# A change to a kernel

A Trainium2 kernel in Tile. Each change is traced through the code before it is run; then its result is given, and at the end why.

## The inputs

From the reference program:

~~~python
D_MODEL = 1024
BATCH = 1
SEQ = 1024
DEPTH = 1
F32 = jnp.float32
GRID_W = 64
CTX_LEN = 256
CHUNK = 64
EPS = 1e-6
MASK_LOG = -1e4
F_FLOOR = 1e-6
HG_HEADS = 4
HG_DK = 128
HG_DV = 128
HG_FDIM = HG_HEADS * HG_DK
HG_WIDTH = HG_HEADS * HG_DV
GLA_HEADS = 4
GLA_DK = 64
GLA_DV = 128
GLA_KEY = GLA_HEADS * GLA_DK
GLA_WIDTH = GLA_HEADS * GLA_DV
GLA_LOWRANK = 16
GLA_NORMALIZER = 16.0
GDN_HEADS = 8
GDN_DK = 128
GDN_DV = 128
GDN_KEY = GDN_HEADS * GDN_DK
GDN_WIDTH = GDN_HEADS * GDN_DV
CONV_K = 3
D_MIX = HG_WIDTH + GLA_WIDTH + GDN_WIDTH
IN_LAYOUT = (
    ("hg_q", HG_FDIM), ("hg_f", 2 * HG_FDIM), ("hg_i", HG_WIDTH), ("hg_gate", HG_WIDTH),
    ("gla_q", GLA_KEY), ("gla_k", GLA_KEY), ("gla_v", GLA_WIDTH), ("gla_gk", 2 * GLA_LOWRANK),
    ("gla_gate", GLA_WIDTH),
    ("gdn_qkv", 2 * GDN_KEY + GDN_WIDTH), ("gdn_a", 2 * GDN_HEADS), ("gdn_b", 2 * GDN_HEADS),
    ("gdn_gate", GDN_WIDTH),
)
IN_SIZES = tuple(size for _, size in IN_LAYOUT)
def setup_inputs(seed: int = 0) -> dict:
    key = jax.random.key(seed)
    ks = jax.random.split(key, 17)
    nrm = lambda k, shape, s: s * jax.random.normal(k, shape, F32)
    dt = jnp.exp(jax.random.uniform(ks[15], (DEPTH, 2, GDN_HEADS), F32,
                                    math.log(1e-3), math.log(1e-1)))
    return {
        "x": nrm(ks[0], (BATCH, SEQ, D_MODEL), 1.0),
        "c": nrm(ks[1], (BATCH, D_MODEL), 1.0),
        "ctx": nrm(ks[2], (BATCH, CTX_LEN, D_MODEL), 1.0),
        "c_ctx": nrm(ks[3], (D_MODEL,), 1.0),
        "w_ada": nrm(ks[4], (DEPTH, D_MODEL, 3 * D_MODEL), 0.5 * D_MODEL ** -0.5),
        "b_ada": nrm(ks[5], (DEPTH, 3 * D_MODEL), 0.02),
        "norm_pre": 1.0 + nrm(ks[6], (DEPTH, D_MODEL), 0.02),
        "norm_post": 1.0 + nrm(ks[7], (DEPTH, D_MODEL), 0.02),
        "w_in": nrm(ks[8], (DEPTH, D_MODEL, N_IN), D_MODEL ** -0.5),
        "hg_lb_logits": nrm(ks[9], (DEPTH, 2, HG_FDIM), 0.5),
        "gla_w_gk2": nrm(ks[10], (DEPTH, 2, GLA_LOWRANK, GLA_KEY), GLA_LOWRANK ** -0.5),
        "gla_b_gk2": nrm(ks[11], (DEPTH, 2, GLA_KEY), 0.1),
        "gdn_conv_w": nrm(ks[12], (DEPTH, CONV_K, 2 * GDN_KEY + GDN_WIDTH), CONV_K ** -0.5),
        "gdn_a_log": jnp.log(jax.random.uniform(ks[13], (DEPTH, 2, GDN_HEADS), F32, 1.0, 16.0)),
        "gdn_dt_bias": jnp.log(jnp.expm1(dt)),
        "out_norm_w": 1.0 + nrm(ks[14], (DEPTH, D_MIX), 0.02),
        "w_out": nrm(ks[16], (DEPTH, D_MIX, D_MODEL), D_MIX ** -0.5),
    }
def setup_inputs(seed=0):
    import zlib
    import numpy as np
    out = dict(_drawn_inputs(seed))
    spreads = {}
    factors = {'ctx': 4.004,
     'c_ctx': 6.455,
     'norm_pre': 6.141,
     'norm_post': 8.0,
     'gla_b_gk2': 8.0,
     'out_norm_w': 8.0}
    for name, (base, spread) in spreads.items():
        noise = np.random.default_rng([zlib.crc32(name.encode()), seed]).standard_normal(out[name].shape)
        drawn = base * np.exp(spread * noise) if base else spread * noise
        out[name] = __import__('jax').numpy.asarray(drawn.astype(out[name].dtype))
    for name, factor in factors.items():
        out[name] = (out[name] * factor).astype(out[name].dtype)
    return out
~~~

## The kernel

This version passes the check below. Parts that the changes do not touch are left out, as marked.

~~~python
from contextlib import ExitStack
import concourse.bass as bass
import concourse.tile as tile
from concourse import mybir
from concourse._compat import with_exitstack
F32 = mybir.dt.float32
F32R = mybir.dt.float32r
BF16 = mybir.dt.bfloat16
U8 = mybir.dt.uint8
AF = mybir.ActivationFunctionType
ALU = mybir.AluOpType
AX = mybir.AxisListType
PSUM = bass.MemoryType.PSUM
DRAM = bass.MemoryType.DRAM
EPS = 1e-6
F_FLOOR = 1e-6
D = 1024
KB = 8
NL = 1024
NC = 256
NT = NL + NC
CL = NL // 128
CT = NT // 128
# ... lines 24 to 28 left out
ORDER = ([8, 9] + list(range(8)), [9, 8] + list(range(7, -1, -1)))
def ap(base, off, dims):
    return bass.AP(base.tensor, base.offset + off, [list(base.ap[0])] + [list(d) for d in dims])
@with_exitstack
def trunk_kernel(ctx: ExitStack, tc: tile.TileContext, x, c, ctxt, c_ctx, w_ada, b_ada, norm_pre,
                 norm_post, w_in, hg_lb_logits, gla_w_gk2, gla_b_gk2, gdn_conv_w, gdn_a_log,
                 gdn_dt_bias, out_norm_w, w_out, k_f32, out, dbg=None):
# ... lines 36 to 40 left out
    V, S, G, T = nc.vector, nc.scalar, nc.gpsimd, nc.tensor
    def pool(es, name, bufs=1, side="right", space=None):
        kw = dict(name=name, bufs=bufs)
        if space is None:
            kw.update(side=side, reuse_waits="tile")
        else:
            kw.update(space=space)
        return es.enter_context(tc.tile_pool(**kw))
    hps, gps = ExitStack(), ExitStack()
    hp = pool(hps, "hp", side="left")
# ... lines 51 to 57 stand in the diff
    dramu = pool(ctx, "dramu", 1, space=DRAM)
    def bank(shape, dt=F32):
        return mm.tile(shape, dt, tag="mm", name="mmt")
    kf = cst.tile([128, 129], F32, name="kf")
# ... lines 62 to 75 stand in the diff
    pc = cst.tile([128, 140], F32, name="pc")
    modA = cst.tile([128, KB, 2], F32, name="modA")
    modB = cst.tile([128, KB, 2], F32, name="modB")
    cond = cst.tile([128, KB, 2], F32, name="cond")
# ... lines 80 to 94 left out
        V.tensor_tensor(s, dst, dst, op=ALU.mult)
        V.tensor_tensor(s, s, src, op=ALU.mult)
        V.tensor_scalar(s, s, -0.5, 1.5, op0=ALU.mult, op1=ALU.add)
        V.tensor_tensor(dst, dst, s, op=ALU.mult)
    def load_w(cols, n, nk=KB):
        parts = []
        hk = 512 // n if n >= 128 else 4
        for j in range(KB // hk):
            whi = wp.tile([128, hk, n], F32R, tag="whi", name="whi")
            wlo = wp.tile([128, hk, n], F32R, tag="wlo", name="wlo")
            whb = wp.tile([128, hk, n], BF16, tag="whb", name="whb")
            wr = wp.tile([128, hk, n], F32, tag="wr", name="wr", bufs=2)
            o = 0
            for (c0, m) in cols:
                nc.sync.dma_start(out=wr[:, :, o:o + m],
                                  in_=w_in[0, j * hk * 128:(j + 1) * hk * 128, c0:c0 + m].rearrange("(k p) n -> p k n", p=128))
# ... lines 111 to 117 stand in the diff
        ps = pj.tile([n, nt], F32, tag="pj", name="pjt")
        for k in range(KB):
            T.matmul(ps, w[k][0], hT[:, k, t0:t0 + nt], start=(k == 0), stop=False)
            T.matmul(ps, w[k][2], hL[:, k, t0:t0 + nt], start=False, stop=False)
            T.matmul(ps, w[k][1], hT[:, k, t0:t0 + nt], start=False, stop=(k == KB - 1))
        return ps
    def proj_tm(w, n, t0):
        ps = pj.tile([128, n], F32, tag="pj", name="pjt")
# ... lines 126 to 130 left out
    tp = pool(ctx, "tp", 2)
    with ExitStack() as es:
# ... lines 133 to 144 left out
        pt = bank([128, 140])
# ... lines 146 to 149 left out
        S.activation(ct, c_c, AF.Tanh, scale=0.5)
        V.tensor_scalar(ct, ct, 0.5, 0.5, op0=ALU.mult, op1=ALU.add)
# ... lines 152 to 164 left out
        def norm_rows(t0, n):
            i0, i1 = t0 // 128, (t0 + n) // 128
            for i in range(i0, i1):
                jk = ep.tile([128, D], BF16, tag="jk", name="jk", bufs=1)
                S.activation(jk, xts[i], AF.Square, accum_out=ssx[:, i:i + 1])
            V.tensor_scalar(ssx[:, i0:i1], ssx[:, i0:i1], 1.0 / D, EPS, op0=ALU.mult, op1=ALU.add)
            rsqrt(ep, rx[:, i0:i1], ssx[:, i0:i1], i1 - i0, "xr%d" % i0)
            for i in range(i0, i1):
# ... lines 173 to 179 stand in the diff
            for k in range(KB):
                wa = ew.tile([128, D], F32, tag="wa", name="wa", bufs=6)
                nc.sync.dma_start(out=wa, in_=w_ada[0, k * 128:(k + 1) * 128, half * D:(half + 1) * D])
                wah = ew.tile([128, D], F32R, tag="wah", name="wah", bufs=3)
                wal = ew.tile([128, D], F32R, tag="wal", name="wal", bufs=3)
                S.copy(wah, wa)
# ... lines 186 to 202 left out
        V.scalar_tensor_tensor(modA, modA, 1.0, npb, op0=ALU.add, op1=ALU.mult)
# ... lines 204 to 207 left out
        for (t0, n) in SEGS:
            s = 0 if t0 < NL else 1
            if t0 == 0:
                norm_rows(*SEGS[1])
# ... lines 212 to 218 stand in the diff
                hf = ep.tile([128, 512], F32, tag="hf", name="hf", bufs=4)
                S.activation(hf[:, 0:n], px[:, 0:n // 128, :].rearrange("p a b -> p (a b)"), AF.Identity,
                             scale=modA[:, k, s:s + 1], bias=modB[:, k, s:s + 1])
                V.tensor_copy(hT[:, k, t0:t0 + n], hf[:, 0:n])
                (G if k % 3 == 2 else V).tensor_tensor(hL[:, k, t0:t0 + n], hf[:, 0:n],
                                                       hT[:, k, t0:t0 + n].bitcast(F32), op=ALU.subtract)
    def merge(*streams):
        live = [[t0, j, g, n[0] if n else -1, None] for j, (t0, g, *n) in enumerate(streams)]
        now = 0
        while live:
# ... lines 229 to 232 left out
            now = max(now, e[0])
# ... lines 234 to 247 left out
    def gate_proj(goff, sg):
        w = load_w([(goff, 128)], 128)
        for (t0, n) in LSEGS:
            ps = proj_cm(w, 128, t0, n)
            th = tp.tile([128, 512], F32, tag="th", name="th")
# ... lines 253 to 266 left out
    def gate_back(hidx):
        sg = []
        for g in range(2):
            t = tp.tile([128, 512], F32, tag="sg", name="sg")
# ... lines 271 to 276 stand in the diff
            if qT is not None:
                s2 = tp.tile([128, 512], F32, tag="th", name="s2")
                S.activation(s2, qT[:, 512 * g:512 * g + 512], AF.Square, scale=128.0 * EPS ** 0.5)
            S.activation(sq, Ops[g], AF.Square)
            V.scalar_tensor_tensor(sg[g], Ops[g], onwh[:, hidx:hidx + 1], sg[g], op0=ALU.mult, op1=ALU.mult)
            nc.gpsimd.dma_start(out=u_dram[hidx, :, 512 * g:512 * g + 512], in_=sg[g])
# ... lines 283 to 299 stand in the diff
    abias = gp.tile([128, CT, 16], F32, name="abias")
    beta = gp.tile([128, CT, 16], F32, name="beta")
# ... lines 302 to 329 stand in the diff
        for i in range(CT):
            T.transpose(pt[:, i, :], abT[:, i * 128:(i + 1) * 128], ident[0:32, 0:32])
        nc.scalar.dma_start(out=dtb[:, 0, :], in_=gdn_dt_bias.rearrange("o d h -> o (d h)").broadcast_to([128, 16]))
        nc.scalar.dma_start(out=dtb[:, 1, :], in_=gdn_a_log.rearrange("o d h -> o (d h)").broadcast_to([128, 16]))
        ea = dtb[:, 1, :]
        S.activation(ea, ea, AF.Exp)
# ... lines 336 to 338 left out
        V.tensor_scalar(beta, beta, 0.5, 0.5, op0=ALU.mult, op1=ALU.add)
        V.scalar_tensor_tensor(y, Z, -1.0, Z, op0=ALU.mult, op1=ALU.max)
        S.activation(y, y, AF.Exp, scale=-1.0)
        V.tensor_scalar(z1, y, 2.0, None, op0=ALU.add)
        V.reciprocal(z1, z1)
        V.tensor_tensor(z1, z1, y, op=ALU.mult)
        V.tensor_tensor(z2, z1, z1, op=ALU.mult)
# ... lines 346 to 348 left out
        V.scalar_tensor_tensor(y, y, 1.0, z1, op0=ALU.add, op1=ALU.mult)
        V.tensor_scalar(Z, Z, 0.0, None, op0=ALU.max)
        V.scalar_tensor_tensor(Z, y, 2.0, Z, op0=ALU.mult, op1=ALU.add)
        V.scalar_tensor_tensor(g, Z[:, :, 0:16], -1.0, ea[:, None, :].broadcast_to([128, CT, 16]),
                               op0=ALU.mult, op1=ALU.mult)
        pb = bank([128, CT, 16])
# ... lines 355 to 358 left out
        T.matmul(pb2, ones.broadcast_to([128, 128]), g, start=True, stop=True)
        S.activation(dend, pb2, AF.Exp)
        V.tensor_tensor(kgs, pb2, bcol, op=ALU.subtract)
# ... lines 362 to 366 left out
        V.scalar_tensor_tensor(neb[:, :, 0:8], eb[:, :, 0:8], -1.0, beta[:, :, 0:8], op0=ALU.mult, op1=ALU.mult)
        V.tensor_scalar(neb[:, :, 8:16], eb[:, :, 8:16], -1.0, None, op0=ALU.mult)
        for j, src in enumerate((bcol, eb)):
            V.tensor_copy(spl[:, :, 0, :], src)
            V.tensor_tensor(rem, src, spl[:, :, 0, :], op=ALU.subtract)
            V.tensor_copy(spl[:, :, 1, :], rem)
# ... lines 373 to 382 stand in the diff
        yv = tp.tile([128, 512], F32, tag="yv", name="yv")[:, 0:n]
        S.activation(yv, ps, AF.Copy, scale=conv_c[:, 1, blk:blk + 1])
        y3 = yv.rearrange("p (r l) -> p r l", l=L)
        p3 = ps.rearrange("p (r l) -> p r l", l=L)
# ... lines 387 to 390 left out
        th = tp.tile([128, 512], F32, tag="th", name="th")[:, 0:n]
        S.activation(th, yv, AF.Tanh, scale=0.5)
        dst = yv if dst is None else dst
# ... lines 394 to 400 stand in the diff
        rr = td2.tile([128, CT], F32, tag="rr", name="rr")
        ss = td2.tile([128, CT], F32, tag="ss", name="ss")
        w = load_w([(O_DK + 128 * h, 128)], 128) if h else w_first[1]
        for (t0, n) in SEGS:
# ... lines 405 to 414 stand in the diff
        G.tensor_tensor(sc[:, 0, :], ss, rr, op=ALU.mult)
        G.tensor_scalar(sc[:, 0, :], sc[:, 0, :], 0.5, None, op0=ALU.mult)
        G.tensor_tensor(sc[:, 1, :], rr, rr, op=ALU.mult)
        for d in range(2):
            G.tensor_tensor(sc[:, 2 + d, :], sc[:, 1, :], beta[:, :, 8 * d + h], op=ALU.mult)
        G.tensor_tensor(sc[:, 4, :], sc[:, 1, :], neb[:, :, h], op=ALU.mult)
        yield 2.0
    def delta_qv(h, st):
        VQ = big_tile([128, NT + NL], "VQ")
        vtok = VQ[:, 0:NT].rearrange("p (c k) -> p c k", k=128)
        qT = VQ[:, NT:NT + NL]
        w = load_w([(O_DV + 128 * h, 128)], 128)
        for (t0, n) in SEGS:
            raw = conv_silu(w, 16 + h, t0, n)
            pt = bank([128, 4, 128])
# ... lines 430 to 432 left out
            V.tensor_tensor(vtok[:, c0:c0 + nc_, :], pt[:, 0:nc_, :],
                            st["sc"][:, 0, c0:c0 + nc_].unsqueeze(2).broadcast_to([128, nc_, 128]), op=ALU.mult)
            yield 1.2e-2 * n
        w = load_w([(O_DQ + 128 * h, 128)], 128)
        for (t0, n) in LSEGS:
            conv_silu(w, h, t0, n, qT[:, t0:t0 + n])
            yield 1.2e-2 * n
# ... lines 440 to 446 stand in the diff
            for d in range(2):
                row_bcast(br[:, d, :], h, d, 0, i, False, d == 1)
            ksl = kh[:, i * 128:(i + 1) * 128]
            T.matmul(br[:, 2, :], ksl, ksl, start=True, stop=True)
# ... lines 451 to 464 stand in the diff
        tf = dram.tile([4, CT, 2, 32, 32], F32, tag="tf", name="tf")
        tn = dram.tile([4, CT, 2, 32, 32], F32, tag="tn", name="tn")
        UU = big_tile([104, 2, 32, 32], "UU", 1)
# ... lines 468 to 478 left out
        def store(dst, d, src):
            nc.sync.dma_start(out=dst[:, :, d].rearrange("q c i j -> (q c) i j"), in_=src[64 * d:64 * d + 40])
        store(tf, 1, U)
        store(tn, 0, U)
        V.tensor_copy(U2, U.rearrange("p a b -> p b a"))
        store(tf, 0, U2)
# ... lines 485 to 511 stand in the diff
            pz = bank([128, 5, 32])
# ... lines 513 to 541 stand in the diff
        V.tensor_copy(TF[64:128, :, 1, 0:64], pz[64:128])
        yield 4.0
# ... lines 544 to 625 stand in the diff
                prep(step + 1)
            chain(step)
            if step >= 1 and step < CT - 1:
                pgen(step + 1)
# ... lines 630 to 632 left out
            if step == 3:
                yield need(("finish", h - 1))
                for g in range(2):
                    Ops.append(po.tile([128, 512], F32, tag="po", name="po"))
# ... lines 637 to 644 left out
    def need(*keys):
        return lambda: all(h < 0 or (n, h) in done for n, h in keys)
    st = [{} for _ in range(8)]
# ... lines 648 to 658 left out
    def delta_finish():
        for h in range(8):
            yield need(("gate", h))
            yield from finish(8 + h, st[h]["Ops"], st[h]["sg"], st[h]["qT"])
            done.add(("finish", h))
# ... lines 664 to 670 stand in the diff
            if j >= 1 and j < 9:
                yield need(("finish", j - 3))
                yield from delta_qv(j - 1, st[j - 1])
# ... lines 674 to 698 left out
    hx = pool(hxs, "hx", 2)
# ... lines 700 to 705 left out
    V.tensor_tensor(lw, lb_c, lb_c, op=ALU.subtract)
    S.activation(lw, lw, AF.Exp)
    V.reciprocal(lr, lw)
    V.tensor_tensor(lw, lw, lr, op=ALU.mult)
    V.tensor_tensor(lw, lw, lw, op=ALU.subtract)
    V.tensor_scalar(lbB, lw, -0.5, 0.5, op0=ALU.mult, op1=ALU.add)
    V.tensor_tensor(lbA, lw, lbB, op=ALU.add)
    def linear_scan(st):
        q, Fd, K, heads = (st[n] for n in ("q", "Fd", "K", "heads"))
# ... lines 715 to 720 left out
        for n, (p0, pk, _, _) in enumerate(heads):
            for g in range(2):
                pa = bank([128, 4, 128])
# ... lines 724 to 729 left out
        for lev in range(7):
# ... lines 731 to 735 left out
            for n, (p0, pk, _, _) in enumerate(heads):
                for g in range(2):
                    pa = bank([128, 4, 128])
# ... lines 739 to 748 left out
            kv = ap(K, m, [[2 * m, nbt], [NT - m, 2], [1, m]])
            V.tensor_tensor(kv, kv, ap(Fd, 0, [[2 * m, nbt], [NT + m, 2], [0, m]]), op=ALU.mult)
            fl = ap(Fd, 0, [[NT, 2], [2 * m, nbt]])
            V.tensor_tensor(fl, fl, ap(Fd, m, [[NT, 2], [2 * m, nbt]]), op=ALU.mult)
            yield 4.5 + 1.5 * (nh - 1)
# ... lines 754 to 767 stand in the diff
                keys(step + 1)
# ... lines 769 to 775 stand in the diff
                if step:
                    V.scalar_tensor_tensor(Sn, Sx[d], Fd[:, d, i * 128:i * 128 + 1], pn, op0=ALU.mult, op1=ALU.add)
                else:
                    V.tensor_copy(Sn, pn)
                Sx[d] = Sn
            yield 2.5
        for n, (p0, pk, vt, hidx) in enumerate(heads):
# ... lines 783 to 785 left out
            for g in range(2):
                o = po.tile([128, 512], F32, tag="po", name="po")
                for j in range(4):
                    i = 4 * g + j
                    js = slice(j * 128, j * 128 + 128)
# ... lines 791 to 801 left out
    def v_pair(off, par):
        w = load_w([(off, 256)], 256)
        vt = hxp[par].tile([128, CT, 256], F32, tag="vp", name="vp")
        for i in range(CT):
            ps = proj_tm(w, 256, i * 128)
# ... lines 807 to 812 left out
    def hg_proj(h, st, prev):
# ... lines 814 to 819 left out
        K = hxp[h % 2].tile([128, 2, NT], F32, tag="K", name="K")
        for d in range(2):
# ... lines 822 to 824 left out
            for (t0, n) in SEGS:
                ps = proj_cm(w, 128, t0, n)
                th = tp.tile([128, 512], F32, tag="th", name="th")
# ... lines 828 to 834 left out
        for (t0, n) in LSEGS:
            ps = proj_cm(w, 128, t0, n)
            th = tp.tile([128, 512], F32, tag="th", name="th")
            xs = tp.tile([128, 512], F32, tag="yv", name="xs")
            S.activation(th, ps, AF.Tanh, scale=0.5)
            S.activation(xs, ps, AF.Copy, scale=0.5 * 128 ** -0.5)
            V.scalar_tensor_tensor(q[:, t0:t0 + n], th, 1.0, xs, op0=ALU.add, op1=ALU.mult)
# ... lines 842 to 864 stand in the diff
                    S.activation(es, es, AF.Exp, scale=-1.0)
                    yield 4.0e-3 * n
        gk = decays()
        for i, t in enumerate(pair_steps(O_GV + 256 * p, p, st)):
# ... lines 869 to 874 left out
        S.activation(K, K, AF.Ln, bias=1.0)
        for e in range(2):
            V.scalar_tensor_tensor(Fd[:, e], Fd[:, e], 0.0, K[:, e], op0=ALU.min, op1=ALU.subtract)
        S.activation(Fd, Fd, AF.Exp, scale=1.0 / 16)
        w = load_w([(O_GK + 128 * p, 128)], 128)
        for (t0, n) in SEGS:
            ps = proj_cm(w, 128, t0, n)
# ... lines 882 to 886 left out
        for (t0, n) in LSEGS:
            ps = proj_cm(w, 128, t0, n)
            S.activation(q[:, t0:t0 + n], ps, AF.Copy, scale=64 ** -0.5)
            yield 1.1e-2 * n
        st.update(q=q, Fd=Fd, K=K,
                  heads=[(64 * n, 64, vt[:, :, 128 * n:128 * n + 128], 4 + 2 * p + n)
                         for n in range(2)])
    st = [{} for _ in range(6)]
# ... lines 895 to 943 left out
    def out_tiles(gs, W, before):
        tiles = [(g, i) for g in gs for i in range(CL)]
        N = len(tiles)
        ld, sp = {}, {}
        for k in range(-2, N):
# ... lines 949 to 959 left out
            for nh in range(2):
                ns = slice(512 * nh, 512 * nh + 512)
                ps = pj.tile([128, 512], F32, tag="pj", name="pjt")
# ... lines 963 to 994 left out
    def last_proj():
        yield from lin_proj(5)
        hps.close()
        f1 = late["f1"] = pool(ctx, "f1", side="left")
        fw = late["fw"] = pool(ctx, "fw", 6, side="left")
        W[0] = load_wo(f1, fw, groups[0])
# ... lines 1001 to 1017 stand in the diff
        row_scales(f1, 0, 4, EPS)
    merge((0, linear_scan(st[4])), (0, last_proj()), *fin)
    hxe.close()
    f1, fw, ng = late["f1"], late["fw"], late["ng"]
    f2 = pool(ctx, "f2", side="left")
# ... lines 1023 to 1029 left out
    tiles = out_tiles((0, 1, 2, 3), W, {(1, 0): [next_wo(2)], (2, 0): [next_wo(3)]})
# ... lines 1031 to 1054 left out
def kernel(**inputs):
# ... lines 1056 to 1063 left out
    for name, a in [(n, inputs[n]) for n in _INS] + [("k_f32", kf)]:
        a = _np.ascontiguousarray(a)
        arrays[f"in_{name}_dram"] = a
        args.append(nc.dram_tensor(f"in_{name}_dram", a.shape, _mybir.dt.from_np(a.dtype), kind="ExternalInput").ap())
    for i, (shape, dtype) in enumerate(_OUTS):
        dt = _mybir.dt.from_np(_np.dtype(dtype))
        args.append(nc.dram_tensor(f"out_{i}_dram", shape, dt, kind="ExternalOutput").ap())
# ... lines 1071 to 1075 left out
~~~

## The check

Each version is built for the chip and then run in the instruction-level simulator with its race detector on. The run must end, and the outputs must be finite and agree with the reference within bounds. A version can fail by a data race, a semaphore race, a deadlock, NaN or inf, wrong values, a read of memory that it has not written, or a refusal by the build. The simulator fills memory that was never written with NaN and refuses most reads of bytes that still belong to an earlier tile. Tile gives a tile its slot at its first write; tiles of one tag take their slots in the order in which the code first writes them, while other ready work may be reordered; a deadlock over slots is found when the kernel is built.

## Change 1, to the kernel above

~~~diff
--- before.py
+++ after.py
@@ -51,7 +51,7 @@
     wp = pool(hps, "wp", 4, side="left")
     cst = pool(ctx, "cst")
     pj = pool(ctx, "pj", 2, space=PSUM)
-    mm = pool(ctx, "mm", 2, space=PSUM)
+    mm = pool(ctx, "mm", 3, space=PSUM)
     ch = pool(ctx, "ch", 1, space=PSUM)
     po = pool(ctx, "po", 2, space=PSUM)
     dram = pool(ctx, "dram", 2, space=DRAM)
@@ -62,14 +62,16 @@
     nc.sync.dma_start(out=kf, in_=k_f32[:, 0:129])
     ident, ones = kf[:, 0:128], kf[:, 128:129]
     lmask = cst.tile([128, 7, 128], U8, name="lmask")
-    sel = cst.tile([48, 16], BF16, name="sel")
+    sel = cst.tile([112, 16], BF16, name="sel")
+    oneb = cst.tile([128, 1], BF16, name="oneb")
+    V.memset(oneb, 1.0)
     idb = cst.tile([128, 128], BF16, name="idb")
     V.tensor_copy(idb, ident)
     zb = cst.tile([1, 1], BF16, name="zb")
     V.memset(zb, 0.0)
     dmask = cst.tile([128, 3, 128], BF16, name="dmask")
     u_dram = dramu.tile([16, 128, NL], F32, name="u_dram")
-    lr_dram = dramu.tile([32, NT], F32, name="lr_dram")
+    lr_dram = dramu.tile([2, 7, 16, NT], BF16, name="lr_dram")
     gate_dram = dramu.tile([8, 128, NL], F32, name="gate_dram")
     hT = hp.tile([128, KB, NT], F32R, name="hT")
     hL = hp.tile([128, KB, NT], BF16, name="hL")
@@ -111,7 +113,7 @@
                 o += m
             S.copy(whi, wr)
             G.tensor_tensor(wlo, wr, whi.bitcast(F32), op=ALU.subtract)
-            G.tensor_copy(whb, wr)
+            S.copy(whb, wr)
             parts += [(whi[:, k, :], wlo[:, k, :], whb[:, k, :]) for k in range(hk)]
         return parts
     def proj_cm(w, n, t0, nt):
@@ -173,7 +175,7 @@
                 V.tensor_scalar(xts[i], xts[i], rx[:, i:i + 1], None, op0=ALU.mult)
         load_rows(*SEGS[0])
         norm_rows(*SEGS[0])
-        pa = [ch.tile([4, 512], F32, tag=f"ch{j}", name=f"ch{j}") for j in range(2)]
+        pa = [ch.tile([4, 512], F32, tag="ch", name="ch"), bank([4, 512])]
         pa += [po.tile([4, 512], F32, tag="po", name="po") for j in range(2)]
         pm = pj.tile([128, 16, 4], F32, tag="pj", name="pm")
         for half in range(2):
@@ -212,7 +214,7 @@
             elif s == 0:
                 norm_rows(*SEGS[2])
             for k in range(KB):
-                pl, tag = ((mm, "mm"), (ch, "ch0"), (po, "po"), (mm, "mm"), (ch, "ch1"), (po, "po"))[k % 6]
+                pl, tag = ((mm, "mm"), (po, "po"), (mm, "mm"), (ch, "ch"), (po, "po"), (mm, "mm"))[k % 6]
                 px = pl.tile([128, 4, 128], F32, tag=tag, name=tag + "x")
                 for j in range(n // 128):
                     T.transpose(px[:, j, :], xts[t0 // 128 + j][:, k * 128:(k + 1) * 128], ident)
@@ -271,6 +273,17 @@
             nc.scalar.dma_start(out=t, in_=gate_dram[hidx, :, 512 * g:512 * g + 512])
             sg.append(t)
         return sg
+    def split_sq(sq, n):
+        sb = tp.tile([128, 2, 512], BF16, tag="sb", name="sb", bufs=1)
+        S.copy(sb[:, 0, 0:n], sq[:, 0:n])
+        G.tensor_tensor(sb[:, 1, 0:n], sq[:, 0:n], sb[:, 0, 0:n], op=ALU.subtract)
+        return sb
+    def col_sums(sb, n):
+        pss = bank([128, 4])
+        for j in range(n // 128):
+            for p in range(2):
+                T.matmul(pss[:, j:j + 1], sb[:, p, j * 128:(j + 1) * 128], oneb, start=(p == 0), stop=(p == 1))
+        return pss
     def finish(hidx, Ops, sg, qT=None):
         for g in range(2):
             sq = tp.tile([128, 512], F32, tag="sq", name="sq", bufs=1)
@@ -283,17 +296,16 @@
             if qT is not None:
                 yield 1.5
                 V.tensor_tensor(sq, sq, s2, op=ALU.add)
+            sb = split_sq(sq, 512)
             yield 1.5
-            pss = bank([128, 4])
-            for j in range(4):
-                T.matmul(pss[:, j:j + 1], sq[:, j * 128:(j + 1) * 128], ones, start=True, stop=True)
+            pss = col_sums(sb, 512)
             V.tensor_copy(ssall[:, hidx, 4 * g:4 * g + 4], pss)
     gp = pool(gps, "gp", side="left")
     td2 = pool(gps, "td2", 2, side="left")
     def big_tile(shape, tag, bufs=2, dt=F32):
         return gp.tile(shape, dt, tag=tag, name=tag, bufs=bufs)
     TFb = gp.tile([128, 15, 2, 128], F32, name="TFb")
-    TN = gp.tile([128, CT, 2, 64], F32, name="TN")
+    TN = gp.tile([128, 5, 2, 64], F32, name="TN")
     G.memset(TFb, 0.0)
     G.memset(TN, 0.0)
     nbcol = gp.tile([128, CT, 16], F32, name="nbcol")
@@ -302,28 +314,36 @@
     neb = gp.tile([128, CT, 16], F32, name="neb")
     kgs = gp.tile([128, CT, 16], F32, name="kgs")
     dend = gp.tile([128, CT, 16], F32, name="dend")
-    Bsp = gp.tile([48, NT + NL], BF16, name="Bsp")
+    Bsp = gp.tile([112, NT], BF16, name="Bsp")
     def delta_gates():
         w = w_first[0]
         abT = big_tile([32, NT], "kh", 3)
         for (t0, n) in SEGS:
             ps = proj_cm(w, 64, t0, n)
             S.copy(abT[:, t0:t0 + n], ps[0:32])
-            l2 = tp.tile([64, 512], F32, tag="th", name="l2")
-            S.copy(l2[32:64, 0:n], ps[32:64])
-            nc.gpsimd.dma_start(out=lr_dram[:, t0:t0 + n], in_=l2[32:64, 0:n])
-        big = big_tile([128, 8, CT, 32], "A")
+            l2 = tp.tile([64, 512], F32, tag="yv", name="l2")[32:64, 0:n]
+            lp = tp.tile([64, 2, 512], BF16, tag="sb", name="lp", bufs=1)[32:64, :, 0:n]
+            ll = tp.tile([64, 512], BF16, tag="sq", name="ll", bufs=1)[32:64, 0:n]
+            S.copy(l2, ps[32:64])
+            S.copy(lp[:, 0, :], l2)
+            G.tensor_tensor(l2, l2, lp[:, 0, :], op=ALU.subtract)
+            S.copy(lp[:, 1, :], l2)
+            G.tensor_tensor(ll, l2, lp[:, 1, :], op=ALU.subtract)
+            for c, part in enumerate((lp[:, 0, :], lp[:, 1, :]) * 3 + (ll,)):
+                nc.sync.dma_start(out=lr_dram[:, c, :, t0:t0 + n], in_=part)
+        big = [big_tile([128, 4, CT, 32], "A", 3) for _ in range(2)]
         tri = td2.tile([128, 2, 128], F32, tag="Dt", name="tri")
         nc.scalar.dma_start(out=tri, in_=k_f32[:, 256:512].rearrange("p (a b) -> p a b", a=2))
-        self = td2.tile([48, 16], F32, tag="self", name="self", bufs=1)
-        nc.scalar.dma_start(out=self, in_=k_f32[0:48, 512 + 7 * 128:512 + 7 * 128 + 16])
-        V.tensor_copy(sel, self)
+        self = td2.tile([112, 16], F32, tag="self", name="self", bufs=1)
+        for p0 in (0, 64):
+            nc.scalar.dma_start(out=self[p0:p0 + 48], in_=k_f32[0:48, 512 + 7 * 128:512 + 7 * 128 + 16])
+            V.tensor_copy(sel[p0:p0 + 48], self[p0:p0 + 48])
         V.tensor_scalar(dmask[:, 0, :], tri[:, 1, :], -1e9, 1e9, op0=ALU.mult, op1=ALU.add)
         V.tensor_scalar(dmask[:, 1, :], tri[:, 1, :], 1e9, -1e9, op0=ALU.mult, op1=ALU.add)
         V.tensor_scalar(dmask[:, 2, :], tri[:, 0, :], 1e9, -1e9, op0=ALU.mult, op1=ALU.add)
         V.tensor_scalar(onwh, onw_c, 0.5, None, op0=ALU.mult)
-        Z, y, z1, z2 = (big[:, j] for j in range(4))
-        g, bcol, eb, rem = (big[:, 4 + j // 2, :, 16 * (j % 2):16 * (j % 2) + 16] for j in range(4))
+        Z, y, z1, z2 = (big[0][:, j] for j in range(4))
+        g, bcol, eb, rem = (big[1][:, j // 2, :, 16 * (j % 2):16 * (j % 2) + 16] for j in range(4))
         spl = big_tile([128, CT, 3, 16], "VQ", dt=BF16)
         dtb = big_tile([128, 2, 16], "VQ")
         pt = bank([128, CT, 32])
@@ -373,10 +393,11 @@
             V.tensor_tensor(rem, rem, spl[:, :, 1, :], op=ALU.subtract)
             V.tensor_copy(spl[:, :, 2, :], rem)
             for i in range(0, CL if j else CT, 2):
-                ptb = bank([48, 2, 128], BF16)
+                ptb = bank([112, 2, 128], BF16)
+                rows = slice(64 * j, 64 * j + 48)
                 for i2 in range(2):
-                    T.transpose(ptb[:, i2, :], spl[:, i + i2, :, :].rearrange("p a b -> p (a b)"), idb)
-                S.copy(Bsp[:, j * NT + i * 128:j * NT + (i + 2) * 128], ptb.rearrange("p a b -> p (a b)"))
+                    T.transpose(ptb[rows, i2, :], spl[:, i + i2, :, :].rearrange("p a b -> p (a b)"), idb)
+                S.copy(Bsp[rows, i * 128:(i + 2) * 128], ptb[rows].rearrange("p a b -> p (a b)"))
     def conv_silu(w, blk, t0, n, dst=None):
         ps = proj_cm(w, 128, t0, n)
         L = 64 if t0 < NL else NC
@@ -394,7 +415,8 @@
         V.scalar_tensor_tensor(dst, th, 1.0, yv, op0=ALU.add, op1=ALU.mult)
         return dst
     def row_bcast(dst, h, d, j, i, start, stop):
-        T.matmul(dst, sel[:, 8 * d + h:8 * d + h + 1].broadcast_to([48, 128]), Bsp[:, j * NT + i * 128:j * NT + (i + 1) * 128],
+        rows = slice(64 * j, 64 * j + 48)
+        T.matmul(dst, sel[rows, 8 * d + h:8 * d + h + 1].broadcast_to([48, 128]), Bsp[rows, i * 128:(i + 1) * 128],
                  start=start, stop=stop)
     def delta_k(h, st):
         kh = st["kh"] = big_tile([128, NT], "kh", 3)
@@ -405,10 +427,9 @@
             conv_silu(w, 8 + h, t0, n, kh[:, t0:t0 + n])
             sq = tp.tile([128, 512], F32, tag="th", name="sq")
             S.activation(sq[:, 0:n], kh[:, t0:t0 + n], AF.Square)
+            sb = split_sq(sq, n)
             yield 1.2e-2 * n
-            pss = bank([128, 4])
-            for j in range(n // 128):
-                T.matmul(pss[:, j:j + 1], sq[:, j * 128:(j + 1) * 128], ones, start=True, stop=True)
+            pss = col_sums(sb, n)
             V.tensor_scalar(ss[:, t0 // 128:(t0 + n) // 128], pss[:, 0:n // 128], 4 * EPS, None, op0=ALU.add)
         rsqrt(td2, rr, ss, CT, "rk")
         sc = st["sc"] = td2.tile([128, 5, CT], F32, tag="sc", name="sc", bufs=3)
@@ -440,7 +461,7 @@
         st["vtok"], st["qT"] = vtok, qT
     def delta_a(h, st):
         kh = st["kh"]
-        A = st["A"] = big_tile([128, CT, 2, 128], "A")
+        A = st["A"] = [big_tile([128, 5, 2, 128], "A", 3) for _ in range(2)]
         for i in [8, 9, 0, 7, 1, 6, 2, 5, 3, 4]:
             br = bank([128, 3, 128])
             T.matmul(br[:, 0:2, :], idb, dmask[:, 0:2, :], start=True, stop=False)
@@ -451,14 +472,16 @@
             Dt = td2.tile([128, 2, 128], F32, tag="Dt", name="Dt", bufs=2)
             S.activation(Dt[:, 0, :], br[:, 0, :], AF.Exp, scale=-1.0, bias=abias[:, i, h:h + 1])
             S.activation(Dt[:, 1, :], br[:, 1, :], AF.Exp, bias=abias[:, i, 8 + h:9 + h])
-            s0, s1 = ORDER[0].index(i), ORDER[1].index(i)
-            V.scalar_tensor_tensor(ap(A, s0 * 256, [[128 + (s1 - s0) * 256, 2], [1, 128]]), Dt, st["sc"][:, 1, i:i + 1],
-                                   br[:, 2:3, :].broadcast_to([128, 2, 128]), op0=ALU.mult, op1=ALU.mult)
+            for d in range(2):
+                s = ORDER[d].index(i)
+                V.scalar_tensor_tensor(A[s // 5][:, s % 5, d, :], Dt[:, d, :], st["sc"][:, 1, i:i + 1], br[:, 2, :],
+                                       op0=ALU.mult, op1=ALU.mult)
             yield 1.5
         ud = dram.tile([4, CT, 2, 32, 32], F32, tag="ud", name="ud")
         for q in range(4):
-            nc.sync.dma_start(out=ud[q].rearrange("c d i j -> i (c d) j"),
-                              in_=A[32 * q:32 * q + 32, :, :, 32 * q:32 * q + 32].rearrange("p c d j -> p (c d) j"))
+            for j in range(2):
+                nc.sync.dma_start(out=ud[q, 5 * j:5 * j + 5].rearrange("c d i j -> i (c d) j"),
+                                  in_=A[j][32 * q:32 * q + 32, :, :, 32 * q:32 * q + 32].rearrange("p c d j -> p (c d) j"))
         st["ud"] = ud
     def delta_sub(h, st):
         ud = st["ud"]
@@ -485,27 +508,25 @@
         store(tn, 1, U2)
         st["tf"], st["tn"] = tf, tn
     def delta_levels(h, st, s0):
-        A, tf, tn = st["A"], st["tf"], st["tn"]
+        A, tf, tn = st["A"][s0 // 5], st["tf"], st["tn"]
         p0 = 10 * h % 15
         p = (p0 + s0) % 15
         for q in range(4):
             rows, c64 = slice(32 * q, 32 * q + 32), 32 * (q % 2)
             nc.sync.dma_start(out=TFb[rows, p:p + 5, :, 32 * q:32 * q + 32].rearrange("p c d j -> p (c d) j"),
                               in_=tf[q, s0:s0 + 5].rearrange("c d i j -> i (c d) j"))
-            if s0 == 0:
-                nc.scalar.dma_start(out=TN[rows, :, :, c64:c64 + 32].rearrange("p c d j -> p (c d) j"),
-                                    in_=tn[q].rearrange("c d i j -> i (c d) j"))
+            nc.scalar.dma_start(out=TN[rows, :, :, c64:c64 + 32].rearrange("p c d j -> p (c d) j"),
+                                in_=tn[q, s0:s0 + 5].rearrange("c d i j -> i (c d) j"))
         st["TF"] = [TFb[:, (p0 + s) % 15] for s in range(CT)]
         yield 5.0
-        ss = slice(s0, s0 + 5)
         TF = TFb[:, p:p + 5]
         for d in range(2):
             py = bank([128, 5, 32])
             for s in range(5):
                 for j in range(2):
                     a, b = 64 * j, 64 * j + 32
-                    tt = TF[b:b + 32, s, 0, b:b + 32] if d == 0 else TN[b:b + 32, s0 + s, 1, 32:64]
-                    T.matmul(py[a:a + 32, s, :], A[b:b + 32, s0 + s, d, a:a + 32], tt, start=True, stop=True)
+                    tt = TF[b:b + 32, s, 0, b:b + 32] if d == 0 else TN[b:b + 32, s, 1, 32:64]
+                    T.matmul(py[a:a + 32, s, :], A[b:b + 32, s, d, a:a + 32], tt, start=True, stop=True)
             ys = td2.tile([128, 5, 32], F32, tag="ys2", name="ys", bufs=1)
             for j in range(2):
                 S.activation(ys[64 * j:64 * j + 32], py[64 * j:64 * j + 32], AF.Copy, scale=-1.0)
@@ -513,29 +534,29 @@
             for s in range(5):
                 for j in range(2):
                     a, b = 64 * j, 64 * j + 32
-                    t1 = TN[a:a + 32, s0 + s, 0, 0:32] if d == 0 else TF[a:a + 32, s, 1, a:a + 32]
+                    t1 = TN[a:a + 32, s, 0, 0:32] if d == 0 else TF[a:a + 32, s, 1, a:a + 32]
                     T.matmul(pz[a:a + 32, s, :], t1, ys[a:a + 32, s, :], start=True, stop=True)
                     T.matmul(pz[b:b + 32, s, :], ys[a:a + 32, s, :], t1, start=True, stop=True)
             for j in range(2):
                 a, b = 64 * j, 64 * j + 32
                 if d == 0:
                     V.tensor_copy(TF[a:a + 32, :, 0, b:b + 32], pz[a:a + 32])
-                    S.copy(TN[b:b + 32, ss, 0, 0:32], pz[b:b + 32])
+                    S.copy(TN[b:b + 32, :, 0, 0:32], pz[b:b + 32])
                 else:
-                    V.tensor_copy(TN[a:a + 32, ss, 1, 32:64], pz[a:a + 32])
+                    V.tensor_copy(TN[a:a + 32, :, 1, 32:64], pz[a:a + 32])
                     S.copy(TF[b:b + 32, :, 1, a:a + 32], pz[b:b + 32])
             yield 3.0
         pz = bank([128, 5, 64])
         for d in range(2):
             py = bank([64, 5, 64])
             for s in range(5):
-                tt = TF[64:128, s, 0, 64:128] if d == 0 else TN[64:128, s0 + s, 1, :]
-                T.matmul(py[:, s, :], A[64:128, s0 + s, d, 0:64], tt, start=True, stop=True)
+                tt = TF[64:128, s, 0, 64:128] if d == 0 else TN[64:128, s, 1, :]
+                T.matmul(py[:, s, :], A[64:128, s, d, 0:64], tt, start=True, stop=True)
             ys = td2.tile([64, 5, 64], F32, tag="ys2", name="ys2", bufs=1)
             S.activation(ys, py, AF.Copy, scale=-1.0)
             for s in range(5):
                 if d == 0:
-                    T.matmul(pz[0:64, s, :], TN[0:64, s0 + s, 0, :], ys[:, s, :], start=True, stop=True)
+                    T.matmul(pz[0:64, s, :], TN[0:64, s, 0, :], ys[:, s, :], start=True, stop=True)
                 else:
                     T.matmul(pz[64:128, s, :], ys[:, s, :], TF[0:64, s, 1, 0:64], start=True, stop=True)
         V.tensor_copy(TF[0:64, :, 0, 64:128], pz[0:64])
@@ -544,82 +565,101 @@
     def delta_scan(h, st):
         TF, kh, vtok, qT, sc = (st[n] for n in ("TF", "kh", "vtok", "qT", "sc"))
         Ops = st["Ops"] = []
-        cb = [ch.tile([128, 4, 128], F32, tag=f"ch{d}", name=f"ch{d}") for d in range(2)]
+        cb = ch.tile([128, 2, 2, 128], F32, tag="ch", name="ch")
         left = [8, 8]
         Sx = [[None] * (CT + 1) for _ in range(2)]
         vn = [[None] * CT for _ in range(2)]
         pq = [[None] * CT for _ in range(2)]
+        qg = [[None] * CT for _ in range(2)]
         kg = [[None] * CT for _ in range(2)]
         vb = [[None] * CT for _ in range(2)]
         def small(tag, bufs):
             return td2.tile([128, 128], F32, tag=tag, name=tag, bufs=bufs)
+        def keys(step):
+            two = [ORDER[d][step] for d in range(2)]
+            later = 1 if step == 0 else 11 - step
+            pt = bank([128, 2, 128])
+            now = td2.tile([128, 2, 128], F32, tag="kg", name="kg", bufs=2)
+            for d in range(2):
+                T.transpose(pt[:, d, :], kh[:, two[d] * 128:(two[d] + 1) * 128], ident)
+            for d in range(2):
+                i, dh = two[d], 8 * d + h
+                kg[d][step] = now[:, d, :]
+                S.activation(kg[d][step], pt[:, d, :], AF.Copy, scale=kgs[:, i, dh:dh + 1])
+            if later < CT - 1:
+                then = td2.tile([128, 2, 128], F32, tag=f"kl{step % 3}", name="kl", bufs=1)
+                for d in range(2):
+                    i, dh = two[1 - d], 8 * d + h
+                    kg[d][later] = then[:, d, :]
+                    S.activation(kg[d][later], pt[:, 1 - d, :], AF.Copy, scale=kgs[:, i, dh:dh + 1])
         def prep(step):
+            i = ORDER[0][step]
+            vb[0][step] = small("vb", 2)
+            G.tensor_scalar(vb[0][step], vtok[:, i, :], sc[:, 2, i:i + 1], None, op0=ALU.mult)
+            vb[1][step] = vtok[:, ORDER[1][step], :]
+            if kg[0][step] is None and step < CT - 1:
+                keys(step)
+        def pgen(step):
             for d in range(2):
                 i = ORDER[d][step]
-                dh = 8 * d + h
-                if d == 0:
-                    vb[d][step] = small("vb", 2)
-                    G.tensor_scalar(vb[d][step], vtok[:, i, :], sc[:, 2, i:i + 1], None, op0=ALU.mult)
-                else:
-                    vb[d][step] = vtok[:, i, :]
-                if step < CT - 1:
-                    T.transpose(cb[d][:, 3, :], kh[:, i * 128:(i + 1) * 128], ident)
-                    kg[d][step] = small(f"kg{d}", 2)
-                    S.activation(kg[d][step], cb[d][:, 3, :], AF.Copy, scale=kgs[:, i, dh:dh + 1])
-        def pgen(step):
-            for d in range(2):
-                i = ORDER[d][step]
-                br = bank([128, 3, 128])
-                T.matmul(br[:, 0, :], idb, dmask[:, 2 - d, :], start=True, stop=False)
-                row_bcast(br[:, 0, :], h, d, 0, i, False, True)
-                row_bcast(br[:, 2, :], h, d, 1, i, True, True)
+                br = bank([128, 4, 128])
+                row_bcast(br[:, 3, :], h, d, 1, i, True, True)
                 qs = qT[:, i * 128:(i + 1) * 128]
-                T.matmul(br[:, 1, :], kh[:, i * 128:(i + 1) * 128], qs, start=True, stop=True)
-                t = td2.tile([128, 2, 128], F32, tag="Pq", name="Pq", bufs=3)
-                pq[d][step] = t
-                S.activation(t[:, 0, :], br[:, 0, :], AF.Exp, bias=nbcol[:, i, 8 * d + h:8 * d + h + 1])
-                V.tensor_tensor(t[:, 0, :], t[:, 0, :], br[:, 1, :], op=ALU.mult)
-                V.tensor_tensor(t[:, 1, :], qs, br[:, 2, :], op=ALU.mult)
+                if step < 6:
+                    T.matmul(br[:, 0:2, :], idb, dmask[:, 1:3, :], start=True, stop=False)
+                    for e in range(2):
+                        row_bcast(br[:, 1 - e, :], h, e, 0, i, False, e == 1)
+                    T.matmul(br[:, 2, :], kh[:, i * 128:(i + 1) * 128], qs, start=True, stop=True)
+                    for e in (d, 1 - d):
+                        if e == d:
+                            t = td2.tile([128, 128], F32, tag="P", name="P", bufs=3)
+                        else:
+                            t = td2.tile([128, 128], F32, tag=f"P{d}{step}", name="P", bufs=1)
+                        pq[e][step if e == d else 11 - step] = t
+                        S.activation(t, br[:, 1 - e, :], AF.Exp, bias=nbcol[:, i, 8 * e + h:8 * e + h + 1])
+                        V.tensor_tensor(t, t, br[:, 2, :], op=ALU.mult)
+                qg[d][step] = td2.tile([128, 128], F32, tag="qg", name="qg", bufs=3)
+                V.tensor_tensor(qg[d][step], qs, br[:, 3, :], op=ALU.mult)
         def chain(step):
             r = [None, None]
             for d in range(2):
                 i = ORDER[d][step]
                 r[d] = vb[d][step]
                 if step:
-                    T.matmul(cb[d][:, 0, :], kh[:, i * 128:(i + 1) * 128], Sx[d][step], start=True, stop=True)
+                    T.matmul(cb[:, d, 0, :], kh[:, i * 128:(i + 1) * 128], Sx[d][step], start=True, stop=True)
             for d in range(2):
                 i = ORDER[d][step]
                 dh = 8 * d + h
                 if step:
                     r[d] = small("rt", 2)
-                    V.scalar_tensor_tensor(r[d], cb[d][:, 0, :], neb[:, i, dh:dh + 1] if d else sc[:, 4, i:i + 1],
+                    V.scalar_tensor_tensor(r[d], cb[:, d, 0, :], neb[:, i, dh:dh + 1] if d else sc[:, 4, i:i + 1],
                                            vb[d][step], op0=ALU.mult, op1=ALU.add)
             for d in range(2):
-                T.matmul(cb[d][:, 1, :], TF[step][:, d, :], r[d], start=True, stop=True)
+                T.matmul(cb[:, d, 1, :], TF[step][:, d, :], r[d], start=True, stop=True)
             for d in range(2):
                 i = ORDER[d][step]
                 vn[d][step] = small(f"vn{d}", 2)
-                S.activation(vn[d][step], cb[d][:, 1, :], AF.Copy, scale=1.0 if d == 0 else sc[:, 3, i:i + 1])
+                S.activation(vn[d][step], cb[:, d, 1, :], AF.Copy, scale=1.0 if d == 0 else sc[:, 3, i:i + 1])
             if step == CT - 1:
                 return
             for d in range(2):
-                T.matmul(cb[d][:, 2, :], kg[d][step], vn[d][step], start=True, stop=True)
+                T.matmul(cb[:, d, 0, :], kg[d][step], vn[d][step], start=True, stop=True)
             for d in range(2):
                 i = ORDER[d][step]
                 dh = 8 * d + h
                 Sx[d][step + 1] = small(f"S{d}", 3)
                 if step:
-                    V.scalar_tensor_tensor(Sx[d][step + 1], Sx[d][step], dend[:, i, dh:dh + 1], cb[d][:, 2, :],
+                    V.scalar_tensor_tensor(Sx[d][step + 1], Sx[d][step], dend[:, i, dh:dh + 1], cb[:, d, 0, :],
                                            op0=ALU.mult, op1=ALU.add)
                 else:
-                    V.tensor_copy(Sx[d][step + 1], cb[d][:, 2, :])
+                    V.tensor_copy(Sx[d][step + 1], cb[:, d, 0, :])
         def output(step):
             for d in range(2):
                 i = ORDER[d][step]
                 g, js = i // 4, slice((i % 4) * 128, (i % 4) * 128 + 128)
                 left[g] -= 1
-                T.matmul(Ops[g][:, js], Sx[d][step], pq[d][step][:, 1, :], start=False, stop=False)
-                T.matmul(Ops[g][:, js], vn[d][step], pq[d][step][:, 0, :], start=False, stop=(left[g] == 0))
+                T.matmul(Ops[g][:, js], Sx[d][step], qg[d][step], start=False, stop=False)
+                T.matmul(Ops[g][:, js], vn[d][step], pq[d][step], start=False, stop=(left[g] == 0))
         prep(0)
         for step in range(CT):
             if step < CT - 1:
@@ -664,7 +704,7 @@
     def delta_next():
         for j in range(10):
             if j < 8:
-                yield need(("scan", j - 3), ("levels1", j - 2))
+                yield need(("scan", j - 3), ("levels1", j - 2), ("levels0", j - 1))
                 yield from delta_k(j, st[j])
                 yield from delta_a(j, st[j])
                 done.add(("a", j))
@@ -754,14 +794,17 @@
         SS = hx.tile([128, 2, CL, 128], F32, name="SS", bufs=1)
         sg = gate_back(heads[0][3])
         Sx = [None, None]
-        pb = [ch.tile([128, 4, 128], F32, tag=f"ch{d}", name=f"ch{d}") for d in range(2)]
+        pb = ch.tile([128, 2, 2, 128], F32, tag="ch", name="ch")
         kts = [[None] * (CT - 1) for _ in range(2)]
         def keys(step):
+            pt = bank([128, 2, 128])
             for d in range(2):
                 i = ORDER[1 - d][step]
-                T.transpose(pb[d][:, step % 2, :], K[:, d, i * 128:(i + 1) * 128], ident)
-                kts[d][step] = hx.tile([128, 128], F32, tag=f"kt{d}", name="kt")
-                S.copy(kts[d][step], pb[d][:, step % 2, :])
+                T.transpose(pt[:, d, :], K[:, d, i * 128:(i + 1) * 128], ident)
+            kt = hx.tile([128, 2, 128], F32, tag="kt", name="kt")
+            S.copy(kt, pt)
+            for d in range(2):
+                kts[d][step] = kt[:, d, :]
         keys(0)
         for step in range(CT - 1):
             if step < CT - 2:
@@ -769,7 +812,7 @@
             for d in range(2):
                 order = ORDER[1 - d]
                 i = order[step]
-                pn = pb[d][:, 2 + step % 2, :]
+                pn = pb[:, d, step % 2, :]
                 for (p0, pk, vt, _) in heads:
                     T.matmul(pn[p0:p0 + pk, :], kts[d][step][:, p0:p0 + pk], vt[:, i, :], start=True, stop=True)
                 Sn = SS[:, d, order[step + 1], :] if step else hx.tile([128, 128], F32, tag="S0", name="Sc", bufs=4)
@@ -842,23 +885,32 @@
             yield 1.1e-2 * n
         st.update(q=q, Fd=Fd, K=K,
                   heads=[(0, 128, st["vp"][:, :, 128 * (h % 2):128 * (h % 2) + 128], h)])
-    w2 = hx.tile([32, 2, 256], F32, name="w2", bufs=1)
+    w2 = hx.tile([112, 2, 256], BF16, name="w2", bufs=1)
     def gla_proj(p, st):
         if p == 0:
-            G.memset(w2, 0.0)
-            for d in range(2):
-                nc.sync.dma_start(out=w2[16 * d:16 * d + 16, d, :], in_=gla_w_gk2[0, d])
+            wf = tp.tile([112, 2, 256], F32, tag="yv", name="wf")
+            for c in range(7):
+                nc.sync.dma_start(out=wf[16 * c:16 * c + 16], in_=gla_w_gk2[0].rearrange("d r k -> r d k"))
+            wb = tp.tile([112, 2, 256], BF16, tag="sb", name="wb", bufs=1)
+            S.copy(wb, wf)
+            S.copy(w2[0:32], wf[0:32])
+            S.copy(w2[96:112], wf[96:112])
+            G.tensor_tensor(wf[32:64], wf[32:64], wb[32:64], op=ALU.subtract)
+            G.tensor_tensor(wf[64:96], wf[64:96], wb[64:96], op=ALU.subtract)
+            S.copy(w2[32:64], wf[32:64])
+            S.copy(wb[64:96], wf[64:96])
+            G.tensor_tensor(w2[64:96], wf[64:96], wb[64:96], op=ALU.subtract)
         Fd = hxp[p].tile([128, 2, NT], F32, tag="Fd", name="Fd")
         K = hxp[p].tile([128, 2, NT], F32, tag="K", name="K")
         def decays():
             for (t0, n) in SEGS:
-                lrT = tp.tile([128, 512], F32, tag="th", name="lrT")[0:32]
-                nc.gpsimd.dma_start(out=lrT[:, 0:n], in_=lr_dram[:, t0:t0 + n])
+                lrT = tp.tile([128, 2, 512], BF16, tag="th", name="lrT")[0:112]
+                nc.gpsimd.dma_start(out=lrT[:, :, 0:n], in_=lr_dram[:, :, :, t0:t0 + n].rearrange("d c r t -> (c r) d t"))
                 for d in range(2):
                     e = 1 - d
                     j = 2 * d + p
                     ps = pj.tile([128, n], F32, tag="pj", name="pjt")
-                    T.matmul(ps, w2[:, d, 128 * p:128 * p + 128], lrT[:, 0:n], start=True, stop=True)
+                    T.matmul(ps, w2[:, d, 128 * p:128 * p + 128], lrT[:, d, 0:n], start=True, stop=True)
                     fs, es = Fd[:, e, t0:t0 + n], K[:, e, t0:t0 + n]
                     S.activation(fs, ps, AF.Identity, bias=gb_c[:, j:j + 1])
                     V.scalar_tensor_tensor(es, fs, -1.0, fs, op0=ALU.mult, op1=ALU.max)
@@ -1001,17 +1053,19 @@
         ng = late["ng"] = f1.tile([128, D], F32, name="ng")
         bg = f1.tile([128, D], F32, name="bg")
         nc.sync.dma_start(out=bg, in_=b_ada[:, 2 * D:3 * D].broadcast_to([128, D]))
-        nc.sync.dma_start(out=ng, in_=norm_post.broadcast_to([128, D]))
-        pg = [pj.tile([128, 512], F32, tag="pj", name="pjt") for _ in range(2)]
         for k in range(KB):
             wa = f1.tile([128, D], F32, tag="wr2", name="wr2", bufs=2)
             nc.sync.dma_start(out=wa, in_=w_ada[0, 128 * k:128 * (k + 1), 2 * D:3 * D])
-            for j in range(2):
-                T.matmul(pg[j], cond[:, k, 0:1].broadcast_to([128, 128]), wa[:, 512 * j:512 * j + 512],
-                         start=(k == 0), stop=(k == KB - 1))
-            yield 2.5
+            if k:
+                V.scalar_tensor_tensor(ng, wa, cond[:, k, 0:1], ng, op0=ALU.mult, op1=ALU.add)
+            else:
+                V.tensor_scalar(ng, wa, cond[:, k, 0:1], None, op0=ALU.mult)
+            yield 1.5
         for j in range(2):
-            V.tensor_tensor(bg[:, 512 * j:512 * j + 512], bg[:, 512 * j:512 * j + 512], pg[j], op=ALU.add)
+            pg = pj.tile([128, 512], F32, tag="pj", name="pjt")
+            T.matmul(pg, ones.broadcast_to([128, 128]), ng[:, 512 * j:512 * j + 512], start=True, stop=True)
+            V.tensor_tensor(bg[:, 512 * j:512 * j + 512], bg[:, 512 * j:512 * j + 512], pg, op=ALU.add)
+        nc.sync.dma_start(out=ng, in_=norm_post.broadcast_to([128, D]))
         V.tensor_tensor(ng, ng, bg, op=ALU.mult)
         W[1] = load_wo(f1, fw, groups[1])
         row_scales(f1, 8, 8, 512 * EPS * EPS)
~~~

### Trace

1. Hunks in order.
- `mm` 2→3 PSUM slots; `sel` [112,16]; new `oneb`; `lr_dram` [2,7,16,NT] bf16.
- `whb` copy moves to ScalarE.
- `pa`, `px`: tags ch0/ch1 merge into "ch".
- New `split_sq` (tag "sb", bufs=1), `col_sums`; used in `finish` and `delta_k`.
- `TN` CT→5 chunks; `Bsp` [112,NT].
- `delta_gates`: three-way bf16 split into `lr_dram`; `big` as two "A" tiles, bufs 3; `self` loaded at rows 0 and 64.
- `ptb`, `row_bcast` use rows `64*j`.
- `delta_a`: `A` in two halves; `delta_levels` local indices, `TN` reloaded per call.
- `delta_scan`: one `cb` bank, `keys` and `pgen` share work between directions.
- `delta_next` gains `("levels0", j - 1)`.
- `linear_scan`: one `pb` bank, tag "kt".
- `gla_proj`: split `w2`, bf16 `lrT`.
- `last_proj`: gate sum on VectorE, then a ones matmul.

2. PSUM banks. Before: pj 2 + mm 2 + ch0, ch1 + po 2 = 8. After: 2 + 3 + 1 + 2 = 8. `cb` and `pb` are 2·2·128·4 = 2048 B; `br` [128,4,128] is 2048 B; `ptb` 512 B. Each fits a bank. `pa` holds one mm slot through the first half of the modulation loop, with two left.

3. One-bank `cb`. All `cb` matmuls have `start=True, stop=True`, so no group stays open. `cb[:, d, 0, :]` is written, read into `r[d]`, then overwritten by `kg @ vn`; Tile orders that write after the read. The d=1 start clears bits over the bank but not data, so `cb[:,0,0,:]` stays readable (the Trainium skill, "PSUM — Partial Sum Buffer"). `pb[:, d, step % 2, :]` follows the same pattern. Operands use full 128 rows, so no row-tile clash.

4. `col_sums`. For j=0: p=0 start, p=1 accumulates and stops; j=1 starts only after that. Groups are sequential; both operands bf16. hi+lo keeps about 16 bits of positive squares. Does "sb" bufs=1 held across a `yield` deadlock? Suppose `finish` writes sb_A, yields, `delta_k` writes sb_B, then `finish` emits its matmuls. sb_B waits for the release of sb_A, which needs A's matmuls; these need only an mm slot and `oneb`. The mm tiles written between, in code order, come from streams that do not read sb_B, since `delta_k` yields straight after `split_sq`. If `delta_k` resumes first, its `pss` first write precedes A's in tag "mm" order while needing sb_B, which needs A's `pss`: a cycle. Which stream resumes first depends on `merge`, whose lines are left out. The yields are 1.5 for `finish` and 6.1 or 3.1 for `delta_k`; a stream writing second with the longer delay resumes later, but `delta_k` first, `finish` second within its window gives: K writes sb, F writes sb, F resumes after 1.5 and emits `pss` F before `pss` K. That is the cyclic order.

5. Step 4 tested. K at time t runs `split_sq`, then yields 6.1 (before pacing). `finish` at g: first segment yields 1.5, second runs `split_sq` and yields 1.5, third emits `col_sums`. If F's second segment falls in (t, t+4.6), code order is sb_K write, sb_F write, pss_F first write, pss_K first write. sb_F needs sb_K's slot, freed after pss_K's matmuls. pss_K's first write must follow pss_F's, same tag "mm". pss_F's matmul reads sb_F. The three form a cycle whatever `bufs` mm has. Whether `delta_finish` of one head overlaps `delta_k` of a later one: `delta_k(j)` is released by `("scan", j-3)` and levels keys; `finish(h)` follows `("gate", h)`, naturally just after scan h. So finish(j−3) and delta_k(j) may become ready near the same time, and `delta_k` spends most of its 17 time units (before pacing) inside such windows. `delta_qv(j-1)` waits on `("finish", j-3)` after `delta_k(j)`, which shows that finish(j−3) is not assumed done during `delta_k(j)`. The added `("levels0", j-1)` may delay `delta_k(j)` past that finish; the pacing lines are left out. The cycle is possible, not certain.

6. `keys` and "kl". ORDER[0]=[8,9,0..7], ORDER[1]=[9,8,7..0]. Step 0: two=[8,9], later=1, `kg[0][1]` uses chunk 9 = ORDER[0][1]. Step 2: later 9, not below 9, skipped. Steps 3,4,5: later 8,7,6, tags kl0, kl1, kl2; ORDER[0][8]=6=ORDER[1][3]. kl0 of step 0 is last read in chain(1), before keys(3). Steps 6–8 are filled, step 9 needs none. Closed.

7. `pgen`, steps 2–9. `br[:,3]` starts and stops first; the mask matmul opens columns 0:2; e=0 adds into `br[:,1]` (dmask 2), e=1 into `br[:,0]` (dmask 1), matching the old `dmask[:, 2 - d]`. `br[:,2]` starts after both. Step 2, d=0, i=0: `pq[1][9]` gets chunk 0 = ORDER[1][9]. Step 5 fills step 6. Tags P02…P15 are eight distinct slots. Tag "P" takes 2 per step with 3 slots, as "Pq" did; the output lines are left out. `br[:,3]` comes from row tile 64 and the next matmul from the full array into one bank; the simulator's treatment is not stated, a possible conflict. `Bsp` rows 64:112 are written for i<8, and pgen reads only chunks 0–7.

8. Low-rank split. Destination order is (d, c, r, t) sliced at c: 2·16 rows against 32 source partitions, d-major. Parts c0..6: hi, mid, hi, mid, hi, mid, lo. `w2` rows: 0:32 hi, 32:64 mid, 64:96 lo, 96:112 hi. Products: hh, mh, hm, mm, hl, ml, lh; complete but for lo·mid. `lrT` `(c r)` is adjacent in `lr_dram`. `wb` on "sb" and `wf` are written before reads. `ll` shares "sq" with bufs=1 and is released after its DMA.

9. "A" slots. `delta_a` writes order i=8: s0=0, s1=1, both half 0; i=9 half 0; i=0: s=2 and 9, so half 1 starts. At j: A(j−1)[0] is free after levels0(j−1), A(j−2)[1] after levels1(j−2); live are A(j−1)[1] plus two new = 3. `big` uses two. `TN` reloads only diagonal 32-blocks; d=0 rows 0:32, columns 32:64 stay at memset zero, since only `TN[a:a+32,:,1,32:64]` and `TN[b:b+32,:,0,0:32]` are written off-diagonal, and both are rewritten before the 64-level reads them.

10. Final gate. `ng[p,n]` = Σ_k wa[p,n]·cond[p,k]; the ones matmul sums partitions. The `norm_post` DMA follows the matmul reads by Tile's dependency. Same value as before.

11. SBUF: "A" 20→15 KiB, `TN` −2.5 KiB, `Bsp` −2 KiB; kl +3 KiB, P +4 KiB, sb +2 KiB. Near neutral; no total can be formed.

12. Weighing. Indices, banks and values close. The open fault is the "sb"/"mm" cycle of step 5, met at build if any `finish` split lands inside a `delta_k` window over heads 3–7, or the corresponding interleave. It depends on left-out pacing, and `("levels0", j - 1)` plausibly moves `delta_k(j)` later. The row-tile conflict of step 7 ranks second. With five heads offering wide windows, a deadlock over slots found at build is forecast.

Verdict before the run: it deadlocks (chance of passing: 45 in 100).

### Result

The version failed with a data race.

~~~text
PsumBankConflict: PSUM bank conflict (core 0): PE WRITE(mmt_2362) and the earlier PE WRITE(mmt_2362) both use PSUM bank 4, partitions 0-31, and nothing orders them: the earlier instruction is PE instruction #1317 and engine PE is only synchronized with PE instructions through #1284. PSUM collision: two Tensor Engine matmuls from different row tiles (stationary operands at SBUF partitions 64 and 0, tiling mode 64x128) write the same PSUM bank quadrant (partitions 0-127 and 0-127) without ordering. The PE array runs different row tiles of one tiling mode concurrently; on trn2 this is NRT error 1004 (PSUM_COLLISION) at 4 or more fp32 columns per matmul and silently wrong sums at 1-2 columns.
Prior Instruction I-2363 :  PE Matmult out=[dt.float32@mmt_2362_set+384:[[512, 128], [1, 128]]] in=[dt.bfloat16@Bsp_654_set+81920:[[1280, 48], [1, 128]], dt.bfloat16@sel_83_set+1024:[[16, 48], [0, 128]]] start_tensor_calc=True stop_tensor_calc=True tile_size=(64, 128) tile_position=(64, 0) ldweights=False 
Current Instruction I-2365 :  PE Matmult out=[dt.float32@mmt_2362_set+128:[[512, 128], [1, 128]]] in=[dt.bfloat16@Bsp_654_set:[[1280, 48], [1, 128]], dt.bfloat16@sel_83_set:[[16, 48], [0, 128]]] start_tensor_calc=False stop_tensor_calc=False tile_size=(64, 128) tile_position=(0, 0) ldweights=False 
~~~

## Trying a fix

Step 7 named it: I-2363, PE instruction #1317, writes `br[:, 3]` from tile_position (64, 0); I-2365 writes `br[:, 1]` from (0, 0), both in bank 4, with PE synchronized only through #1284. The row-64 broadcast needs its own bank; `delta_a` uses j=0 only.

~~~diff
--- before.py
+++ after.py
@@ -603,8 +603,7 @@
             for d in range(2):
                 i = ORDER[d][step]
-                br = bank([128, 4, 128])
-                row_bcast(br[:, 3, :], h, d, 1, i, True, True)
                 qs = qT[:, i * 128:(i + 1) * 128]
                 if step < 6:
+                    br = bank([128, 3, 128])
                     T.matmul(br[:, 0:2, :], idb, dmask[:, 1:3, :], start=True, stop=False)
                     for e in range(2):
@@ -620,5 +619,7 @@
                         V.tensor_tensor(t, t, br[:, 2, :], op=ALU.mult)
                 qg[d][step] = td2.tile([128, 128], F32, tag="qg", name="qg", bufs=3)
-                V.tensor_tensor(qg[d][step], qs, br[:, 3, :], op=ALU.mult)
+                gain = bank([128, 128])
+                row_bcast(gain, h, d, 1, i, True, True)
+                V.tensor_tensor(qg[d][step], qs, gain, op=ALU.mult)
         def chain(step):
             r = [None, None]
~~~

`gain` takes its own `mm` slot, so row tiles 64 and 0 no longer share a live bank; slot reuse waits for the VectorE read. PSUM stays at eight banks. Through step 5 each direction takes two `mm` tiles instead of one, released by its own readers, so no new cycle appears. The build got past the slot cycle of step 5; later code that the first fault hid is the main remaining risk. Chance of passing: 77 in 100.

The patched version passed the check.

The run confirms that a separate `gain` bank removes the conflict; the patched version was not run on a chip. "Step 7 named it" claims too much: step 7 paired the row-64 broadcast with "the next matmul from the full array", not with the j=0 broadcast. "Needs its own bank" is also too strict: a common row tile or an order between the two writes would keep the rule as well. The patch cures the fault and adds no order between the two. It gives up the packing of the gain into `br`. No other printed call passes j=1.

## Why change 1 failed

The Trainium skill, "PSUM — Partial Sum Buffer", states the rule: software must keep different row tiles of one tiling mode from writing one bank quadrant at the same time, disjoint columns included. Before the change both broadcasts also wrote one `br`, but `sel` and `Bsp` held 48 rows from partition 0, so both used one row tile. For two such writes at the same time, with 4 or more fp32 columns per matmul, the page gives error 1004 on a chip.

The trace in hindsight. Step 7 compared only the adjacent mask matmul and missed the j=0 `row_bcast` one instruction later. `rows = slice(64 * j, 64 * j + 48)` puts the operands of the two calls at partitions 64 and 0, and the PSUM page that step 3 cites states the rule. The two row tiles in one bank could be read from the printed call of `pgen` for steps 2 to 5; the message shows that the race detector does not count the mask matmul between the two writes as ordering them.

Step 12 ranked it below step 5's cycle, itself called "possible, not certain". The build found no deadlock, and the patched version keeps the same "sb" lines. Under the check's rule on first writes, the code order that step 5 supposes would close a cycle "whatever `bufs` mm has"; what it did not show is that `merge` emits that order, and step 12 still rested the forecast on it.

Step 8's "complete but for lo·mid" also leaves out lo·lo; the patched version keeps those lines and passed, so neither product mattered to the check.

To carry over. When a change moves a matmul's operands of fewer than 128 rows to another start partition, list the row tile of every matmul that writes the same PSUM bank quadrant, not only the adjacent one. Writes from two different row tiles of one tiling mode to one bank quadrant need an order between them; otherwise give them separate banks or quadrants, or a common row tile.
